# A change to a kernel

A Trainium2 kernel in Tile. Each change is traced through the code before it is run; then its result is given, and at the end why.

## The inputs

From the reference program:

~~~python
D_MODEL = 1024
BATCH = 1
SEQ = 256
DEPTH = 2
GRID_W = 64
CTX_LEN = 256
ROPE_THETA = 10000.0
NORM_EPS = 1e-6
SUBLN_EPS = 1e-5
LN_EPS = 1e-5
Q_BLOCK = 128
A_GROUPS = 8
A_WIDTH = D_MODEL // 2
A_GROUP_DIM = A_WIDTH // A_GROUPS
A_CHUNK = 128
B_HEADS = 4
B_HEAD_DIM = 64
B_V_DIM = 2 * B_HEAD_DIM
B_WIDTH = B_HEADS * B_V_DIM
B_QK = B_HEADS * 2 * B_HEAD_DIM
EVEN_IN = 3 * A_WIDTH + 2 * B_QK + 2 * B_WIDTH
EVEN_MIX = A_WIDTH + B_WIDTH
EVEN_SPLITS = (A_WIDTH, 2 * A_WIDTH, 3 * A_WIDTH, 3 * A_WIDTH + B_QK,
               3 * A_WIDTH + 2 * B_QK, 3 * A_WIDTH + 2 * B_QK + B_WIDTH)
C_HEADS = 8
C_NOPE = 128
C_ROPE = 64
C_V = 128
C_Q_RANK = 256
C_KV_RANK = 128
C_WIDTH = C_HEADS * C_V
ODD_IN = C_Q_RANK + C_KV_RANK + C_ROPE + C_WIDTH
ODD_SPLITS = (C_Q_RANK, C_Q_RANK + C_KV_RANK, C_Q_RANK + C_KV_RANK + C_ROPE)
N_EVEN = (DEPTH + 1) // 2
N_ODD = DEPTH // 2
F32 = jnp.float32
GLA_HEADS = 4
GLA_VW = D_MODEL // 2
GLA_DV = GLA_VW // GLA_HEADS
GLA_LORA = 16
def setup_inputs(seed=0):
    out = dict(first_inputs(seed))
    for name, value in second_inputs(seed + 1).items():
        if name != "x":
            out[name + "_2"] = value
    return out
def setup_inputs(seed=0):
    import zlib
    import numpy as np
    out = dict(_drawn_inputs(seed))
    spreads = {}
    factors = {'norm_w': 4.775,
     'ada_b': 3.534,
     'a_bs': 7.172,
     'a_ln_w': 7.886,
     'a_ln_b': 8.0,
     'b_lq1': 4.838,
     'b_lk1': 2.781,
     'b_lq2': 200.0,
     'b_lk2': 4.395,
     'b_subln_w': 6.906,
     'c_q_norm_w': 8.0,
     'c_kv_norm_w': 8.0,
     'gla_a_b_2': 4.827,
     'gla_norm_g_2': 4.761,
     'rwkv_w2_2': 8.0,
     'rwkv_a0_2': 3.099,
     'rwkv_k_k_2': 3.323,
     'rwkv_lnx_g_2': 2.803,
     'rwkv_lnx_b_2': 4.949}
    for name, (base, spread) in spreads.items():
        noise = np.random.default_rng([zlib.crc32(name.encode()), seed]).standard_normal(out[name].shape)
        drawn = base * np.exp(spread * noise) if base else spread * noise
        out[name] = __import__('jax').numpy.asarray(drawn.astype(out[name].dtype))
    for name, factor in factors.items():
        out[name] = (out[name] * factor).astype(out[name].dtype)
    return out
~~~

## The kernel

This version passes the check below. Parts that the changes do not touch are left out, as marked.

~~~python
import math
from contextlib import ExitStack, contextmanager
import numpy as np
import concourse.bass as bass
import concourse.bacc as bacc
import concourse.tile as tile
from concourse import mybir
from concourse.bass_utils import run_bass_kernel_spmd
F32 = mybir.dt.float32
F32R = mybir.dt.float32r
U32 = mybir.dt.uint32
F16 = mybir.dt.float16
AF = mybir.ActivationFunctionType
ALU = mybir.AluOpType
AX = mybir.AxisListType
PSUM = bass.MemoryType.PSUM
NOSYNC = mybir.DependencyInfo(mybir.DependencyClass.NoSync, mybir.DependencyReason.DATA)
P = 128
D = 1024
KB = 8
T = 256
def bc(ap, axis, n):
    shape = list(ap.shape)
    shape.insert(axis, n)
    return ap.unsqueeze(axis).to_broadcast(shape)
# ... lines 26 to 31 stand in the diff
MA = (0,)
MC = (0, 1, 3, 4, 6, 7)
MP = (1, 4, 7)
T0 = 1
HP = (1, 0, 1)
BS = 1
class After:
    def __init__(self, K, engine):
        self.K, self.engine = K, engine
    def __getattr__(self, op):
        def issue(*a, **k):
            r = getattr(self.engine, op)(*a, **k)
            self.K.tc.add_manual_dep(r.ins, self.K.lo_ins.name, NOSYNC, reason="weights before routing")
            return r
        return issue
class Halves:
    def __init__(self, *tiles):
        self.tiles = tiles
    def __getitem__(self, at):
        p, k, ts = at
        return self.tiles[k // 4][p, k % 4, ts]
class Ctx:
    def __init__(self, tc, i, o, st):
        self.tc, self.nc, self.i, self.o = tc, tc.nc, i, o
        pool = lambda name, bufs=1, **k: st.enter_context(tc.tile_pool(name=name, bufs=bufs, **k))
        self.cp = pool("cp")
        self.wp = pool("wp")
        self.ps = {}
        self.chain, self.last = False, None
        self.n_lo = 0
        self.held, self.holds = 0, {}
# ... lines 63 to 72 left out
        self.fc = self.cp.tile([P, KB], F32, name="fc")
        self.zero = self.cp.tile([P, KB], F32, name="zero")
# ... lines 75 to 77 left out
    def mm(self, *a, **k):
        ins = self.nc.tensor.matmul(*a, **k).ins
        if self.chain:
            if self.last is not None:
                self.tc.add_manual_dep(ins, self.last.name, NOSYNC, reason="order of the tensor engine")
            self.last = ins
# ... lines 84 to 87 left out
    def acc(self, name="acc"):
        return self.bank("acc", name)
    def aux(self, name="aux"):
        return self.bank("aux", name)
    @contextmanager
    def psum(self, **banks):
        with ExitStack() as st:
            old = dict(self.ps)
            for k, n in banks.items():
                self.ps[k] = st.enter_context(self.tc.tile_pool(name="ps_" + k, bufs=n, space=PSUM, reuse_waits="tile"))
            yield
            self.ps = old
# ... lines 100 to 103 left out
    def split(self, src, cols=1024):
        hi = self.wp.tile([P, 1024], F32R, tag="hi", name="hi", bufs=3)
        lo = self.wp.tile([P, 1024], F32R, tag="lo", name="lo", bufs=3)
        self.n_lo += 1
        e = self.nc.gpsimd if self.pool_lo and self.n_lo % self.pool_lo == 0 or self.held and HP[-self.held] else self.nc.vector
        self.split_to(hi[:, :cols], lo[:, :cols], src[:, :cols], e)
        return hi, lo
    def split_to(self, hi, lo, src, e=None):
        nc = self.nc
        nc.scalar.copy(hi, src)
        e = e or nc.vector
        self.lo_ins = e.tensor_sub(lo, src, hi.bitcast(F32)).ins
# ... lines 116 to 120 left out
    def unit(self, src, cols=1024):
        with self.tc.high_priority(AHEAD):
            return self.split(self.raw(src, cols), cols)
# ... lines 124 to 129 left out
    def to_fm(self, src, xh, xl, pool, mul, add):
        nc = self.nc
        for k in range(0, KB, 2):
# ... lines 133 to 146 left out
    def gemm_tm(self, xh, xl, tts, src, nchunk, evac, use="acc", us=(0, 1)):
        mm = self.nc.tensor.matmul
        for c in range(nchunk):
            acc = {}
            for u in us:
                hi, lo = self.unit(src[c, u])
                for tt in tts:
                    if u == us[0]:
                        acc[tt] = self.bank(use if isinstance(use, str) else use[tt], "acc")
                    a = acc[tt][:, :256]
                    ts = slice(tt * P, tt * P + P)
                    for k in range(4):
                        kk = u * 4 + k
                        ws = slice(k * 256, k * 256 + 256)
                        mm(a, xh[:, kk, ts], hi[:, ws], start=kk == us[0] * 4, stop=False)
                        mm(a, xh[:, kk, ts], lo[:, ws], start=False, stop=False)
                        mm(a, xl[:, kk, ts], hi[:, ws], start=False, stop=kk == us[-1] * 4 + 3)
                    if u == us[-1]:
                        evac(c, tt, a)
    def gemm_tm_steps(self, xh, xl, tts, src, evac):
        mm = self.nc.tensor.matmul
        units = [self.unit(src[u]) for u in range(2)]
        for tt in tts:
            a = self.acc()[:, :256]
            ts = slice(tt * P, tt * P + P)
            for kk in range(KB):
                hi, lo = units[kk // 4]
                ws = slice(kk % 4 * 256, kk % 4 * 256 + 256)
                mm(a, xh[:, kk, ts], hi[:, ws], start=kk == 0, stop=False)
                mm(a, xh[:, kk, ts], lo[:, ws], start=False, stop=False)
                mm(a, xl[:, kk, ts], hi[:, ws], start=False, stop=kk == 7)
                if kk % 2 and kk < 7:
                    yield
            evac(tt, a)
            yield
    def gemm_fm(self, xh, xl, cols, src, n, evac):
        for _ in self.gemm_fm_steps(xh, xl, cols, src, n, evac):
            pass
    def gemm_fm_steps(self, xh, xl, cols, src, n, evac):
        mm = self.nc.tensor.matmul
        w = cols.stop - cols.start
        for m in range(n):
            hi, lo = self.unit(src[m])
            a = self.acc()[:, :w]
            for k in range(KB):
                ws = slice(k * P, k * P + P)
                mm(a, hi[:, ws], xh[:, k, cols], start=k == 0, stop=False)
                mm(a, hi[:, ws], xl[:, k, cols], start=False, stop=False)
                mm(a, lo[:, ws], xh[:, k, cols], start=False, stop=k == KB - 1)
                if k < KB - 1:
                    yield
            evac(m, a)
# ... lines 199 to 244 left out
        cos, sin = half_tables(dim)
        c["rope_" + n] = np.stack([np.tile(cos.T, (P // (dim // 2), 1)),
                                   np.tile(np.concatenate([-sin.T, sin.T]), (P // dim, 1))], 1)
        c["perm_" + n] = swap_matrix(dim)
    c["later"] = b > a
    c["iota"] = np.tile(np.arange(P, dtype=np.float32), (P, 1))
    one2 = np.zeros((1, 32), np.float32)
    one2[0, :2] = 1.0
    c["one2"] = one2
    c = {k: np.ascontiguousarray(v, dtype=np.float32) for k, v in c.items()}
    for k in ("lev", "later"):
        c[k] = c[k].astype(np.uint32)
    return c
def tm_units(w):
    k, n = w.shape
    return w.reshape(2, 4, P, n // 256, 256).transpose(3, 0, 2, 1, 4).reshape(n // 256, 2, P, 1024)
def fm_units(w):
    k, n = w.shape
    return w.reshape(k // P, P, n // P, P).transpose(2, 1, 0, 3).reshape(n // P, P, k)
def cols_pf(v):
    return v.reshape(-1, P).T
def layout(I):
    L = {}
    L["x"] = I["x"].reshape(2, P, D)
    L["ctx"] = I["ctx"].reshape(2, P, D)
    ct = np.zeros((P, KB, 32), np.float32)
    ct[:, :, 0] = I["c"].reshape(KB, P).T
    ct[:, :, 1] = I["c_ctx"].reshape(KB, P).T
    L["ct"] = ct
    L["ada_w"] = np.stack([tm_units(I["ada_w"][l]) for l in range(2)])
    L["ada_b"] = I["ada_b"]
# ... lines 276 to 281 stand in the diff
    L["bs"] = I["a_bs"][0].T
    L["aln"] = np.stack([I["a_ln_w"][0], I["a_ln_b"][0]])
    L["lam"] = np.stack([I[k][0] for k in ("b_lq1", "b_lk1", "b_lq2", "b_lk2")])
    L["subln"] = I["b_subln_w"]
    L["ev_out"] = tm_units(I["even_w_out"][0])
    w = I["odd_w_in"][0]
    L["od_q"] = tm_units(w[:, :256])
    L["od_kv"] = fm_units(w[:, 256:384])
    L["od_kr"] = fm_units(np.concatenate([w[:, 384:448]] * 2, 1))
    L["od_z"] = fm_units(w[:, 448:])
    L["qnw"] = np.concatenate([cols_pf(I["c_q_norm_w"][0]), cols_pf(I["c_kv_norm_w"][0])], 1)
    w = I["c_wq_b"][0].reshape(2, P, 8, 192)
    w = np.concatenate([w[..., :P].reshape(2, P, 1024), w[..., P:].reshape(2, P, 512)], -1)
    L["wq"] = w.reshape(2, P, 3, 512).transpose(2, 1, 0, 3).reshape(3, P, 1024)
    w = I["c_wkv_b"][0].reshape(P, 8, 2, P)
    L["wkv"] = w.transpose(2, 0, 1, 3).reshape(2, P, 1024)
    L["od_out"] = tm_units(I["odd_w_out"][0])
    L["final_w"] = I["final_w"][None]
    L["final_wc"] = cols_pf(I["final_w"])
    w = I["even_w_in_2"][0]
    rw = 1552
    z = lambda n: np.zeros((D, n), np.float32)
    lora = np.concatenate([w[:, rw + 1536:rw + 1600], w[:, 1536:1552], z(48), w[:, rw + 1600:rw + 1696], z(32)], 1)
    L["e2_lora"] = fm_units(lora)
    L["e2_fm"] = np.concatenate([fm_units(w[:, rw + 512 * j:rw + 512 * j + 512]) for j in range(3)])
    L["e2_tm"] = tm_units(w[:, :1536])
    mu = I["rwkv_mu_2"][0]
    pad = lambda v, n: np.concatenate([v, np.zeros((n,) + v.shape[1:], np.float32)])
    L["mu"] = np.concatenate([cols_pf(mu[:1536]), pad(mu[1536:1600], 64)[:, None], pad(mu[1600:], 32)[:, None]], 1)
    rows = lambda v, at: pad(np.concatenate([np.zeros((at,) + v.shape[1:], np.float32), v]), P - at - v.shape[0])
    L["lw"] = np.concatenate([rows(I["rwkv_w2_2"][0], 0), rows(I["rwkv_a2_2"][0], 32), rows(I["rwkv_g2_2"][0], 0),
                              rows(I["gla_a_w2_2"][0], 64)], 1)
    L["w0"] = np.concatenate([I["rwkv_w0_2"], I["gla_a_b_2"]], 1)
    L["rcol"] = np.concatenate([cols_pf(v) for v in (I["rwkv_a0_2"][0], I["rwkv_k_k_2"][0], I["rwkv_k_a_2"][0],
                                                     I["rwkv_r_k_2"][0].reshape(-1), I["rwkv_lnx_g_2"][0],
# ... lines 317 to 328 left out
    L["peer_k"] = skz.reshape(2, P, 2048)
    L["peer_u"] = I["peer_u_2"].reshape(2, P, P, KB, P).transpose(0, 2, 4, 3, 1).reshape(2, P, P, D)
    L["peer_v"] = I["peer_v_2"].reshape(2, P, P, D).transpose(0, 2, 1, 3)
# ... lines 332 to 335 left out
def bcast_rows(ap, n=P):
    return ap.to_broadcast([n, ap.shape[-1]])
def body(tc, i, o, tap=None):
    with ExitStack() as st:
        K = Ctx(tc, i, o, st)
        nc = K.nc
        tap = tap or (lambda name, ap: None)
        xres = K.cp.tile([P, 2, D], F32, name="xres")
        first_block(K, xres, tap)
        second_block(K, xres, tap)
def ada(K, pool, sT, one2, layer, part, c):
    nc = K.nc
    a = K.bank("ext", "ada")
# ... lines 349 to 361 left out
def first_block(K, hl, tap):
    tc, nc, i = K.tc, K.nc, K.i
    mm = nc.tensor.matmul
    with ExitStack() as st:
        fp = st.enter_context(tc.tile_pool(name="fp", bufs=1))
        hc = fp.tile([P, 2, D], F32, name="hc")
        ht = [hl[:, 0, :], hl[:, 1, :], hc[:, 0, :], hc[:, 1, :]]
        sm = fp.tile([P, 64], F32, name="sm")
        sT = fp.tile([P, KB, 32], F32, name="sT")
        nc.sync.dma_start(sT, i["ct"])
        for t in range(2):
            nc.sync.dma_start(ht[t], i["x"][t])
            nc.sync.dma_start(ht[2 + t], i["ctx"][t])
# ... lines 375 to 380 left out
        nw = fp.tile([P, 2, KB], F32, name="nw")
# ... lines 382 to 387 left out
        s1 = fp.tile([P, 2, KB, 2], F32, name="s1")
        sh = fp.tile([P, 2, KB, 2], F32, name="sh")
        gate = fp.tile([P, 2, D], F32, name="gate")
        gate1 = fp.tile([P, D], F32, name="gate1")
        nc.scalar.activation(sT, sT, AF.Silu)
        def emit_ada(layer, part, c, R, after):
            def mm(*a, **k):
                ins = nc.tensor.matmul(*a, **k).ins
                if after is not None:
                    tc.add_manual_dep(ins, after.name, NOSYNC, reason="not to wait for the copy")
            if part < 2:
                ps = K.bank("ext", "adat")
# ... lines 400 to 408 left out
            else:
                ps = K.bank("ext", "adag")
# ... lines 411 to 413 left out
                if layer == 0:
                    nc.scalar.copy(gate[:, :, w], ps.rearrange("p (j d) -> p j d", j=2))
                else:
                    nc.scalar.copy(gate1[:, w], ps[:, :256])
        def ada_steps(pool, layer, parts):
            prev = None
            for c in range(4):
                for part in parts:
                    R, last = ada(K, pool, sT, one2, layer, part, c)
                    if prev:
                        emit_ada(*prev, last)
                    prev = layer, part, c, R
                    yield
            emit_ada(*prev, None)
        def rms_stats(src, n, rcol, eps, junk):
            nc.scalar.activation(junk, src, AF.Square, accum_out=sm[:, rcol:rcol + 1])
            nc.vector.tensor_scalar(sm[:, rcol:rcol + 1], sm[:, rcol:rcol + 1], 1.0 / n, eps, op0=ALU.mult, op1=ALU.add)
            K.rpow(sm[:, rcol:rcol + 1], sm[:, rcol:rcol + 1])
        def normalise(pool, done):
            xn = pool.tile([P, 4, D], F32, name="xn")
            for t in range(4):
                if done:
                    K.holds["p"] = rms_chunks(t)
                else:
                    rms_stats(ht[t], D, t, 1e-6, xn[:, t, :])
            for j in range(4):
                w = slice(j * 256, j * 256 + 256)
                for t in range(4):
                    if t % 2:
                        nc.scalar.mul(xn[:, t, w], ht[t][:, w], sm[:, t:t + 1])
                    else:
                        v = nc.vector.tensor_scalar(xn[:, t, w], ht[t][:, w], sm[:, t:t + 1], None, op0=ALU.mult).ins
                        if done and t >= TH:
                            K.behind(v, var[0])
                        K.holds["v"] = v
            K.held = HN if done else 0
            return xn
        def transposed(xn, k):
            ps = K.aux("xnT")
            for t in range(4):
                nc.tensor.transpose(ps[:, t * P:t * P + P], xn[:, t, k * P:k * P + P], K.ident)
            return ps
        def modulate(pool, layer, k, src, xh, xl):
            y = pool.tile([P, 512], F32, tag="mody", name="mody", bufs=2)
            for c in range(2):
                w = slice(c * T, c * T + T)
                g, b = s1[:, layer, k, c:c + 1], sh[:, layer, k, c:c + 1]
                if k % 3 == 2 or layer and k in MA:
                    nc.scalar.activation(y[:, w], src[:, w], AF.Identity, bias=b, scale=g)
                else:
                    v = nc.vector.tensor_scalar(y[:, w], src[:, w], g, b, op0=ALU.mult, op1=ALU.add).ins
                    if layer and k == HV:
                        K.holds["v"] = v
                    if not (layer and k in MC):
                        nc.scalar.activation(xh[:, k, w], src[:, w], AF.Identity, bias=b, scale=g)
            if k % 3 == 2 or layer and k in MC + MA:
                nc.scalar.copy(xh[:, k, :], y)
            e = nc.gpsimd if (k in MP if layer else k % 3 == 1) else nc.vector
            e.tensor_sub(xl[:, k, :], y, xh[:, k, :].bitcast(F32))
        var = [None]
        def rms_chunks(t):
            v = sm[:, t:t + 1]
            nc.vector.reduce_sum(v, sq4[:, t, :], axis=AX.X)
            var[0] = nc.vector.tensor_scalar(v, v, 1.0 / D, 1e-6, op0=ALU.mult, op1=ALU.add).ins
            return K.rpow(v, v).ins
        def square(t, c, pool):
            jk = pool.tile([P, 256], F32, tag="sqj", name="sqj", bufs=1)
            nc.scalar.activation(jk, ht[t][:, c * 256:c * 256 + 256], AF.Square, accum_out=sq4[:, t, c:c + 1])
        xp = st.enter_context(tc.tile_pool(name="xp", bufs=1))
        def xhl():
            return (xp.tile([P, KB, 512], F32R, tag="xh", name="xh"), xp.tile([P, KB, 512], F32R, tag="xl", name="xl"))
        def rope_fm(dst, src, sp):
            ps = K.aux("rot")
            mm(ps[:, :T], permax, src, start=True, stop=True)
            t1 = sp.tile([P, T], F32, tag="ropet", name="ropet", bufs=1)
            t2 = sp.tile([P, T], F32, tag="ropeu", name="ropeu", bufs=1)
            nc.gpsimd.tensor_mul(t1, src, rope[:, 0, :])
            nc.vector.tensor_mul(t2, ps[:, :T], rope[:, 1, :])
# ... lines 492 to 512 stand in the diff
            for k in range(KB):
                modulate(f2, 1, k, transposed(xn, k), xh, xl)
        with tc.tile_pool(name="f3", bufs=1, reuse_waits="tile") as f3:
            nc.sync.dma_start(K.fc, i["final_wc"])
            odd_layer(K, f3, xh, xl, xhl, ht, hc, rope_fm, gate1, square, tap)
        for t in range(2):
            K.holds["p"] = rms_chunks(t)
        for j in range(4):
            w = slice(j * 256, j * 256 + 256)
# ... lines 522 to 532 stand in the diff
    fa_ = ExitStack()
    fa = fa_.enter_context(tc.tile_pool(name="fa", bufs=1, reuse_waits="tile"))
    V = fa.tile([P, 4, 512], F32, name="V")
    ws = fa.tile([P, 8, P], F32, name="ws")
# ... lines 537 to 552 stand in the diff
        nc.vector.bn_stats(st6, V[:, t, :])
        nc.vector.bn_aggr(stat[:, t, 0:2], st6)
        nc.vector.tensor_scalar(stat[:, t, 1:2], stat[:, t, 1:2], 1e-5, None, op0=ALU.add)
        K.rpow(stat[:, t, 2:3], stat[:, t, 1:2])
        nc.vector.tensor_scalar(V[:, t, :], V[:, t, :], stat[:, t, 0:1], stat[:, t, 2:3], op0=ALU.subtract, op1=ALU.mult)
        nc.gpsimd.tensor_mul(V[:, t, :], V[:, t, :], aln[:, 0, :])
        nc.gpsimd.tensor_add(V[:, t, :], V[:, t, :], aln[:, 1, :])
    def mix_groups():
        for g in range(8):
            w = slice(g * 64, g * 64 + 64)
            ps = K.aux("mixed")[:, :256].rearrange("p (t d) -> p t d", t=4)
            mm(ps, ws[:, g, :], V[:, :, w], start=True, stop=True)
            nc.vector.scalar_tensor_tensor(U[:, :, w], ps, bs[:, g:g + 1], U[:, :, w], op0=ALU.add, op1=ALU.mult)
    def evac(c, t, a):
        seg, cc = divmod(c, 2)
        s = slice(cc * 256, cc * 256 + 256)
        if seg == 0:
            nc.scalar.activation(V[:, t, s], a, AF.Gelu)
            if cc == 1:
                gate_tile(t)
        elif seg == 1:
            nc.scalar.activation(U[:, t, s], a, AF.Gelu)
        elif seg == 2:
            z = f1.tile([P, 256], F32, tag="z", name="z", bufs=3)
            if c in FILL:
                nc.scalar.activation(z, a, AF.Tanh, scale=0.5)
                nc.vector.scalar_tensor_tensor(U[:, t, s], z, 1.0, U[:, t, s], op0=ALU.add, op1=ALU.mult)
                nc.vector.scalar_tensor_tensor(U[:, t, s], a, 0.5, U[:, t, s], op0=ALU.mult, op1=ALU.mult)
            else:
                nc.scalar.activation(z, a, AF.Silu)
                nc.vector.tensor_mul(U[:, t, s], U[:, t, s], z)
        elif seg == 3:
            nc.scalar.activation(ZB[:, t, s], a, AF.Silu)
            nc.vector.scalar_tensor_tensor(ZB[:, t, s].rearrange("p (h d) -> p h d", d=P),
                                           ZB[:, t, s].rearrange("p (h d) -> p h d", d=P), 0.8,
                                           bc(subln, 1, 2), op0=ALU.mult, op1=ALU.mult)
# ... lines 589 to 597 stand in the diff
            ada_step()
    nc.scalar.activation(lm[:, 0:2], lm[:, 0:2], AF.Exp)
    nc.vector.tensor_sub(lm[:, 2:3], lm[:, 0:1], lm[:, 1:2])
    nc.vector.tensor_scalar(lm[:, 2:3], lm[:, 2:3], 0.2, -1.0, op0=ALU.add, op1=ALU.mult)
    fa_.close()
    fb = tc.tile_pool(name="fb", bufs=1, reuse_waits="tile")
    fb_ = ExitStack()
    fb = fb_.enter_context(fb)
    heads = fb.tile([P, 2, 4, 512], F32R, name="heads")
    Q = [fb.tile([P, 2, 512], F32R, name="Q%d" % j) for j in range(2)]
    Kt = [fb.tile([P, 2, 2, 512], F32R, name="Kt%d" % j) for j in range(2)]
    H = [slice(0, 64), slice(64, 128)]
    def evac_qk(m, a):
        h = m % 4
        y = fb.tile([P, 512], F32, tag="qk", name="qk", bufs=2)
        nc.scalar.copy(y, a)
        rope_fm([(y[:, :T], slice(0, P))], y[:, :T], fb)
        for r in range(2):
            u, v = H[r], H[1 - r]
            if m < 4:
                q = Q[h % 2][:, r]
                nc.scalar.copy(q[u], y[u])
                nc.vector.tensor_sub(q[v], y[u], q[u].bitcast(F32))
            else:
                k, l = Kt[h % 2][:, r, 0], Kt[h % 2][:, r, 1]
                nc.scalar.copy(k[u], y[u])
                nc.vector.tensor_sub(l[u], y[u], k[u].bitcast(F32))
                if PK > 0:
                    nc.gpsimd.tensor_copy(k[v], k[u].bitcast(F32))
                else:
                    nc.scalar.copy(k[v], y[u])
# ... lines 629 to 632 left out
    ps_.close()
    ps_.enter_context(K.psum(**PS1))
    sc = fb.tile([P, 4, 4, 8], F32, name="sc")
    po = {}
    def scores(t, h):
# ... lines 638 to 643 left out
        for m in range(2):
            for j in range(2):
                mm(ps[m], Q[h % 2][:, m, t * P:t * P + P], Kt[h % 2][:, m, j, ks], start=j == 0, stop=j == 1)
            if t < 2:
                nc.vector.reduce_max(s4[:, m:m + 1], ps[m], axis=AX.X)
        if t >= 2:
            nc.vector.reduce_max(s4[:, 0:2], bank.rearrange("p (m k) -> p m k", m=2), axis=AX.X)
# ... lines 651 to 656 left out
        nc.vector.scalar_tensor_tensor(s4[:, 5:6], s4[:, 5:6], lm[:, 2:3], s4[:, 2:3], op0=ALU.mult, op1=ALU.mult)
# ... lines 658 to 673 left out
    def finish(h):
# ... lines 675 to 682 left out
        for t in range(4):
            nc.vector.scalar_tensor_tensor(ZB[:, t, w], po[h][:, t * P:t * P + P], sv[:, t, 6:7], ZB[:, t, w], op0=ALU.mult, op1=ALU.mult)
        mix_T(ZB, h, heads[:, 0], heads[:, 1])
    def mix_T(src, j, hi, lo):
# ... lines 687 to 689 left out
        K.split_to(hi[:, j, :], lo[:, j, :], ps)
    def project(h):
        for m in (4 + h, h):
            yield from K.gemm_fm_steps(xh, xl, slice(0, 512), i["ev_fm"][m:m + 1], 1, lambda _, a, m=m: evac_qk(m, a))
    for _ in project(0):
        pass
    done, at = [0], [0]
    def ahead():
        for h in range(1, 4):
            for j, _ in enumerate(project(h)):
# ... lines 700 to 702 left out
        for c in FILL:
            yield from K.gemm_tm_steps(xh, xl, range(4), i["ev_tm"][c], lambda t, a: evac(c, t, a))
    ahead = ahead()
    prev = None
    for h in range(4):
        while done[0] < h:
            next(ahead)
        for t in range(4):
            if (h, t) in ADA2:
                ada_step()
            e = scores(t, h)
            at[0] += 1
            for _ in range(GA[h]):
                next(ahead, None)
# ... lines 717 to 721 left out
            for _ in range(GB[h]):
                next(ahead, None)
    for _ in ahead:
        pass
    values(*prev)
    uh, ul = xhl()
    for j in range(4):
        mix_T(U, j, uh, ul)
    finish(3)
    def evac_out(c, t, a):
        s = slice(c * 256, c * 256 + 256)
        tmp = f1.tile([P, 256], F32, tag="z", name="z", bufs=3)
        nc.vector.tensor_mul(tmp, a, gate[:, t // 2, s])
        e = nc.vector if c == 3 else nc.gpsimd
        e.tensor_add(ht[t][:, s], ht[t][:, s], tmp)
        square(t, c, f1)
    K.gemm_tm(Halves(uh, heads[:, 0]), Halves(ul, heads[:, 1]), range(4), i["ev_out"], 4, evac_out, use=OUT)
    ps_.close()
    fb_.close()
def odd_layer(K, f3, xh, xl, xhl, ht, hc, rope_fm, gate1, square, tap):
    nc, i = K.nc, K.i
    mm = nc.tensor.matmul
# ... lines 744 to 763 left out
    ps_ = ExitStack()
    ps_.enter_context(K.psum(aux=4, acc=4))
    K.gemm_tm(xh, xl, range(2), i["od_q"], 1, evac_q)
# ... lines 767 to 778 left out
        mm(ps, K.ones, sq, start=True, stop=True)
# ... lines 780 to 784 left out
    def evac_kr(m, a):
        y = f3.tile([P, 512], F32, tag="y5", name="kr", bufs=2)
        nc.scalar.copy(y, a)
        rope_fm([(y[:, :T], slice(0, P))], y[:, :T], f3)
        K.split_to(Kr[:, 0], Kr[:, 1], y)
    K.gemm_fm(xh, xl, slice(0, 512), i["od_kr"], 1, evac_kr)
    def gates(m):
        def evac(_, a):
            nc.scalar.activation(Z[:, m, :], a, AF.Tanh, scale=0.5)
            nc.vector.scalar_tensor_tensor(Z[:, m, :], Z[:, m, :], 1.0, a, op0=ALU.add, op1=ALU.mult)
        K.gemm_fm(xh, xl, slice(0, T), i["od_z"][m:m + 1], 1, evac)
    def queries(m, hi, lo):
        a = K.acc()[:, :T]
        for k in range(2):
            w = slice(k * 512 + m % 4 * P, k * 512 + m % 4 * P + P)
            mm(a, hi[:, w], cqh[:, k, :], start=k == 0, stop=False)
            mm(a, hi[:, w], cql[:, k, :], start=False, stop=False)
            mm(a, lo[:, w], cqh[:, k, :], start=False, stop=k == 1)
# ... lines 803 to 807 left out
        rope_fm([(y, slice(0, P))], y, f3)
# ... lines 809 to 815 left out
    for n in range(6):
        if n % 2 == 0:
            wq = K.unit(i["wq"][(n // 2 + 2) % 3])
# ... lines 819 to 821 left out
    wk, wv = [K.unit(i["wkv"][u]) for u in range(2)]
# ... lines 823 to 829 left out
    def vals(t, j):
        a = K.acc()
        ts = slice(t * P, t * P + P)
        w = slice(j * 512, j * 512 + 512)
        mm(a, ckh[:, ts], wv[0][:, w], start=True, stop=False)
        mm(a, ckh[:, ts], wv[1][:, w], start=False, stop=False)
        mm(a, ckl[:, ts], wv[0][:, w], start=False, stop=True)
        nc.scalar.copy(Vv[:, t, w], a)
    ps_.close()
    ps_.enter_context(K.psum(**PS2))
# ... lines 840 to 846 left out
    def scores(h, t):
        ts = slice(t * P, t * P + P)
# ... lines 849 to 853 left out
        for j in range(2):
            mm(ps, Qr[:, h, ts], Kr[:, j], start=False, stop=j == 1)
        v = s4[:, h, t]
        nc.vector.reduce_max(v[:, 0:1], ps, axis=AX.X)
# ... lines 858 to 888 left out
    def evac_out(c, t, a):
# ... lines 890 to 892 left out
        nc.vector.tensor_add(ht[t][:, s], ht[t][:, s], tmp)
        square(t, c, f3)
    K.gemm_tm(xh, xl, range(2), i["od_out"], 4, evac_out, use=OU)
    ps_.close()
ALPHA = float((2 * 2) ** 0.25)
class Norm:
    def __init__(self, K, xres, n):
        nc = K.nc
        self.K, self.xres, self.n = K, xres, n
        tile_ = lambda shape, name: K.cp.tile(shape, F32, tag=name, name=name)
        self.gc, self.st, self.mv = tile_([P, 2 * KB], "lngc"), tile_([P, 2, 4, 6], "lnst"), tile_([P, 2, 4], "lnmv")
        nc.sync.dma_start(self.gc, K.i["lnc"][n])
    def load(self, g):
        self.g = g
        for j in range(2):
            self.K.nc.sync.dma_start(g[:, j, :], bcast_rows(self.K.i["ln"][self.n, j:j + 1, :]))
    def partial(self, t, w, acc):
        v = self.xres[:, t, w]
        self.K.nc.vector.scalar_tensor_tensor(v, v, ALPHA, acc, op0=ALU.mult, op1=ALU.add)
    def residual(self, t, w, acc, scale=ALPHA):
# ... lines 913 to 944 left out
    def apply(self, pool, xh, xl):
        nc, xres, mv, gc = self.K.nc, self.xres, self.mv, self.gc
        self.K.held, self.K.holds = HELD, {"v": self.shift, "p": self.root}
# ... lines 948 to 952 left out
        self.K.to_fm(lambda t: xres[:, t, :], xh, xl, pool, gc[:, :KB], gc[:, KB:])
# ... lines 954 to 959 left out
def second_block(K, xres, tap):
    tc, nc, i = K.tc, K.nc, K.i
    with ExitStack() as st:
        xp = st.enter_context(tc.tile_pool(name="xp2", bufs=1))
        def xhl():
            return (xp.tile([P, KB, T], F32R, tag="xh2", name="xh2"), xp.tile([P, KB, T], F32R, tag="xl2", name="xl2"))
# ... lines 966 to 968 left out
        ln, evac = norm(0)
        xh, xl = xhl()
        with tc.tile_pool(name="sw", bufs=1, reuse_waits="tile") as sw, K.psum(acc=4, aux=4):
            K.to_fm(lambda t: xres[:, t, :], xh, xl, sw, K.fc, K.zero)
            fw = sw.tile([P, D], F32, name="fw")
            nc.sync.dma_start(fw, bcast_rows(i["final_w"]))
            for t in range(2):
                nc.gpsimd.tensor_mul(xres[:, t, :], xres[:, t, :], fw)
        with tc.tile_pool(name="s0", bufs=1, reuse_waits="tile") as s0:
            mh, ml = even_mixer_2(K, s0, xh, xl, xhl, ln, tap)
        with K.psum(acc=4, aux=4):
            K.gemm_tm(mh, ml, range(2), i["e2_out"], 4, lambda c, t, a: ln.residual(t, slice(c * 256, c * 256 + 256), a, 1.0), us=(1,))
        pre, (ln, _) = ln, norm(1)
        with tc.tile_pool(name="p0", bufs=1, reuse_waits="tile") as p0:
            peer(K, p0, xres, 0, *xhl(), ln, tap, pre)
        pre, (ln, evac) = ln, norm(2)
        with tc.tile_pool(name="s3", bufs=1, reuse_waits="tile") as s3:
            mh, ml = dsa_mixer(K, s3, *xhl(), xhl, tap, pre)
        with K.psum(acc=4, aux=4):
            K.gemm_tm(mh, ml, range(2), i["o2_out"], 4, evac)
        pre, (ln, _) = ln, norm(3)
        with tc.tile_pool(name="p1", bufs=1, reuse_waits="tile") as p1:
            peer(K, p1, xres, 1, *xhl(), ln, tap, pre)
def dsa_mixer(K, sp, xh, xl, xhl, tap, pre=None):
    nc, i = K.nc, K.i
    mm = nc.tensor.matmul
# ... lines 995 to 1000 left out
    ps_ = ExitStack()
    ps_.enter_context(K.psum(acc=2, po=2, aux=3, ext=1))
    if pre:
        with K.tc.tile_pool(name="fm3", bufs=1, reuse_waits="tile") as fm:
# ... lines 1005 to 1022 left out
    K.pool_lo = 4
    K.gemm_tm(xh, xl, range(2), i["o2_tm"], 1, evac_v)
    if pre:
        pre.gain()
    def evac(m, a):
        n = "a" if m < 9 else "i"
        y = sp.tile([P, T], F32, tag="y", name="y", bufs=3)
        nc.scalar.copy(y, a)
        ps = K.bank("ext", "rot")
        mm(ps[:, :T], perm[n], y, start=True, stop=True)
        u = sp.tile([P, T], F32, tag="u", name="u", bufs=2)
        nc.gpsimd.tensor_mul(y, y, rope[n][:, 0, :])
        nc.vector.tensor_mul(u, ps[:, :T], rope[n][:, 1, :])
        if m < 10:
            d = Q[:, m, :] if m < 8 else (Kt if m == 8 else Ki)
            nc.vector.tensor_add(d, y, u)
        else:
            for r in range(2):
                hs = slice(r * 64, r * 64 + 64)
                nc.vector.tensor_add(Qi[hs, 2 * (m - 10) + r, :], y[hs], u[hs])
    def project(m):
        K.gemm_fm(xh, xl, slice(0, T), i["o2_fm"][m:m + 1], 1, lambda _, a: evac(m, a))
    bias = []
    def select(t):
        w = (t + 1) * P
        ts = slice(t * P, t * P + P)
        sc = sp.tile([P, T], F32, tag="score", name="score", bufs=2)[:, :w]
        for h in range(8):
            ps = K.aux("ix")
            mm(ps[:, :w], Qi[:, h, ts], Ki[:, :w], start=True, stop=True)
# ... lines 1053 to 1060 left out
        for _ in range(8):
# ... lines 1062 to 1068 left out
    mh, ml = xhl()
    st = sp.tile([P, 2, 8, 4], F32, name="st")
    scale = 128.0 ** -0.5
    def attend(t, g):
        w = (t + 1) * P
        ts = slice(t * P, t * P + P)
        pr = []
        for q in range(4):
            h = 4 * g + q
            ps = K.bank("po", "lg")
            mm(ps[:, :w], Q[:, h, ts], Kt[:, :w], start=True, stop=True)
# ... lines 1080 to 1082 left out
            nc.vector.reduce_max(v[:, 0:1], e, axis=AX.X)
# ... lines 1084 to 1096 left out
        K.split_to(mh[:, 4 * g:4 * g + 4, ts], ml[:, 4 * g:4 * g + 4, ts], po.rearrange("p (q s) -> p q s", q=4))
# ... lines 1098 to 1107 left out
    ps_.close()
    K.pool_lo = 0
    return mh, ml
ADA_STEPS = range(10)
PS1 = dict(acc=2, s=2, aux=2, po=1, ext=1)
# ... lines 1113 to 1115 left out
PS2 = dict(acc=4, aux=2, po=2)
# ... lines 1117 to 1133 left out
def peer(K, pool, xres, layer, xh, xl, ln, tap, pre=None):
    nc, i = K.nc, K.i
    mm = K.mm
# ... lines 1137 to 1145 left out
    S = [carve(2048) for _ in range(2)]
# ... lines 1147 to 1150 left out
    pa_.enter_context(K.psum(acc=3))
    px_.enter_context(K.psum(aux=5))
    if pre:
        with K.tc.tile_pool(name="fm%d" % layer, bufs=1, reuse_waits="tile") as fm:
# ... lines 1155 to 1157 left out
    gp = gp_.enter_context(K.tc.tile_pool(name="gate%d" % layer, bufs=1, reuse_waits="tile"))
# ... lines 1159 to 1181 left out
    def route(t):
        sm = small[t]
        m, ix = sm["m"], sm["ix"].bitcast(U32)
# ... lines 1185 to 1188 left out
        cand = sm["cand"]
# ... lines 1190 to 1194 left out
        best, pos = sm["best"], sm["pos"].bitcast(U32)
# ... lines 1196 to 1199 left out
        pa, pb, px = sm["pa"], sm["pb"], sm["px"]
# ... lines 1201 to 1218 left out
        z = sm["z"]
# ... lines 1220 to 1222 left out
        V.reduce_sum(z[:, 8:16], b3, axis=AX.X)
# ... lines 1224 to 1226 left out
        h16 = sm["pos"].bitcast(F16)[:, :P]
        V.tensor_copy(h16, best)
        V.tensor_copy(sm["gh"], h16)
        V.tensor_sub(best, best, sm["gh"])
# ... lines 1231 to 1233 left out
        for c, (p, o) in enumerate(((pa, "i1"), (pb, "i2"))):
# ... lines 1235 to 1242 left out
            V.tensor_reduce(sm[o].rearrange("p (h s) -> p h s", h=8), eq, axis=AX.X, op=ALU.add)
            yield 2.2
        ps = K.aux("it")
        for n, src in enumerate((sm["i1"], sm["i2"], sm["gh"], best)):
# ... lines 1247 to 1263 left out
    def gate(t, n):
# ... lines 1265 to 1275 left out
    U = {}
    def h_block(b, between=None, ahead=0):
        for j in range(b, min(b + ahead + 1, P)):
            if j not in U:
                U[j] = K.unit(i["peer_u"][layer, j])
        hi, lo = U.pop(b)
        a = K.acc("h")[:, :T]
        for k in range(KB):
            ws = slice(k * P, k * P + P)
            mm(a, hi[:, ws], xh[:, k, :], start=k == 0, stop=False)
            mm(a, hi[:, ws], xl[:, k, :], start=False, stop=False)
            mm(a, lo[:, ws], xh[:, k, :], start=False, stop=k == KB - 1)
# ... lines 1288 to 1297 left out
    def out_block(op, acc, *blocks):
        ops = []
        for b in blocks:
            hi, lo = K.unit(i["peer_v"][layer, b])
# ... lines 1302 to 1304 left out
            ops.append((b, hi, lo, ch, cl))
        order = [(0, j, x) for x in ops for j in range(2)] + [(1, j, x) for j in range(2) for x in ops]
        for t, j, (b, hi, lo, ch, cl) in order:
            ts = slice(t * P, t * P + P)
            w = slice(j * 512, j * 512 + 512)
            mm(acc[t][j], ch[:, ts], hi[:, w], start=b == 0, stop=False)
            mm(acc[t][j], ch[:, ts], lo[:, w], start=False, stop=False)
            mm(acc[t][j], cl[:, ts], hi[:, w], start=False, stop=b == P - 1)
    with pa_:
        with px_:
# ... lines 1315 to 1319 left out
            def between(k):
                if n < start:
                    return
                for _ in range(HOTS.count(k)):
# ... lines 1324 to 1326 left out
                for _ in range(GATES.count(k)):
                    if td[0] < T and td[1] - td[0] >= LEAD:
                        gate(td[0], n)
                        td[0] += 1
            K.chain, K.last = True, None
            while td[0] < T:
# ... lines 1333 to 1338 left out
                while bg and budget > 0:
                    c = next(bg[0], None)
# ... lines 1341 to 1347 left out
        tap("n", n)
# ... lines 1349 to 1352 left out
        with K.psum(aux=4), K.tc.tile_pool(name="out%d" % layer, bufs=1, reuse_waits="tile") as op:
# ... lines 1354 to 1377 left out
def even_mixer_2(K, sp, xh, xl, xhl, ln, tap):
    nc, i = K.nc, K.i
    mm = nc.tensor.matmul
# ... lines 1381 to 1405 left out
    nc.sync.dma_start(gnorm, bcast_rows(i["gnorm"]))
    nc.vector.tensor_scalar(gnorm, gnorm, 0.5, None, op0=ALU.mult)
    ps_, mem_ = ExitStack(), ExitStack()
    ps_.enter_context(K.psum(acc=4, aux=4))
    pp = mem_.enter_context(K.tc.tile_pool(name="prep", bufs=1, reuse_waits="tile"))
# ... lines 1411 to 1481 left out
    def rwkv_f(f, r, k, v):
# ... lines 1483 to 1492 left out
        kk, kp, sq = kk4[:, f, :], tmp("kp"), tmp("sq")
# ... lines 1494 to 1496 left out
        nc.gpsimd.tensor_mul(at, kk, Wx)
# ... lines 1498 to 1500 left out
        nc.gpsimd.tensor_mul(kk, kk, ag[:, f, :])
        nc.vector.tensor_mul(Bt[:, f, :], kk, iW)
# ... lines 1503 to 1508 left out
        for t in range(2):
            ts = slice(t * P, t * P + P)
            ps = K.aux("tok")
            for n, src in enumerate((at[:, ts], Bt[:, f, ts], Kt[:, f, ts], v[:, ts])):
# ... lines 1513 to 1518 left out
    for n, m in enumerate((4, 5, 6, 7, 0, 8, 1, 9, 2, 10, 3, 11)):
        K.gemm_fm(xh, xl, slice(0, T), i["e2_fm"][m:m + 1], 1, lambda _, a, m=m: evac_rw(m, a))
        if n == 0:
            low_rank()
    ps_.close()
    mem_.close()
    ps_.enter_context(K.psum(acc=3, aux=2, po=2, ext=1))
    dp = mem_.enter_context(K.tc.tile_pool(name="delta", bufs=1, reuse_waits="tile"))
# ... lines 1527 to 1530 left out
    XX = dp.tile([P, 4, 512], F32, name="XX")
    X = [quad(XX[:, j, :]) for j in range(4)]
# ... lines 1533 to 1538 left out
    def system(j, t, g):
        ts = slice(t * P, t * P + P)
        N = dp.tile([P, 4, P], F32, tag="N", name="N", bufs=2)
        pn = K.acc("N")
        for q in range(4):
# ... lines 1544 to 1547 left out
            mm(ps[:, :256], Bt[:, f, ts], ar, start=True, stop=True)
            mm(ps[:, 256:], Kt[:, f, ts], ar, start=True, stop=True)
# ... lines 1550 to 1553 left out
            mm(pn[:, q * P:q * P + P], AR[:, f, t, hh, 0, :], Bt[:, f, ts], start=True, stop=True)
        nc.vector.tensor_tensor(N, quad(pn), bc(nmask, 1, 4), op=ALU.mult)
        nc.gpsimd.tensor_copy(X[j], bc(K.ident, 1, 4))
        nc.vector.copy_predicated(X[j], bc(lev[:, 0, 0, :], 1, 4), N)
# ... lines 1558 to 1564 left out
    def level(l):
        for j in range(4):
            p1 = K.aux("t1")
            for q in range(4):
                mm(p1[:, q * P:q * P + P], NT[j][:, q, :], X[j][:, q, :], start=True, stop=True)
            nc.scalar.copy(T1[j], quad(p1))
        for j in range(4):
            if l < 5:
# ... lines 1573 to 1575 left out
                nc.vector.copy_predicated(X[j], bc(lev[:, l, 0, :], 1, 4), quad(p2))
# ... lines 1577 to 1587 left out
        py = K.acc("yv")
# ... lines 1589 to 1641 left out
        py = K.aux("ys")
# ... lines 1643 to 1654 left out
    bank = lambda n: K.bank("ext", n)
    def evac_gla(c, t, a):
# ... lines 1657 to 1660 left out
        elif c == 1:
# ... lines 1662 to 1681 left out
            ts = slice(t * P, t * P + P)
            v = ps.rearrange("p (n f s) -> p n f s", n=2, f=2)
            for hh in range(2):
                hs = slice(hh * 64, hh * 64 + 64)
                nc.scalar.copy(qT[hs, :, hh, ts], v[hs, 0])
            nc.scalar.copy(kT[:, :, ts], v[:, 1])
# ... lines 1688 to 1714 left out
    def gla_out(t):
        po = K.bank("po", "go")
        pa = bank("gA")
        for h in range(4):
            f, hh = divmod(h, 2)
            ts = slice(t * P, t * P + P)
            mm(pa[:, h * P:h * P + P], kT[:, f, ts], qT[:, f, hh, ts], start=True, stop=True)
# ... lines 1722 to 1737 left out
    mh, ml = xhl()
# ... lines 1739 to 1748 left out
    def group_norm(t):
        ts = slice(t * P, t * P + P)
# ... lines 1751 to 1768 left out
        nc.vector.tensor_mul(v, quad(ps), G[:, :, ts])
        nc.vector.tensor_add(v, v, BN[:, :, ts])
        K.split_to(mh[:, 4:8, ts], ml[:, 4:8, ts], v)
    def out_half():
        K.pool_lo = PLO
        K.gemm_tm(mh, ml, range(2), i["e2_out"], 4, lambda c, t, a: ln.partial(t, slice(c * 256, c * 256 + 256), a), use=OH, us=(0,))
    def gla_gemm():
        K.gemm_tm(xh, xl, range(2), i["e2_tm"], 6, evac_gla, use="po")
# ... lines 1777 to 1806 left out
    K.pool_lo = PLO2
    group_norm(1)
    ps_.close()
    mem_.close()
    return mh, ml
def kernel(**inputs):
# ... lines 1813 to 1820 left out
    return r.results[0]["out_0"].reshape(1, T, D)
~~~

## The check

Each version is built for the chip and then run in the instruction-level simulator with its race detector on. The run must end, and the outputs must be finite and agree with the reference within bounds. A version can fail by a data race, a semaphore race, a deadlock, NaN or inf, wrong values, a read of memory that it has not written, or a refusal by the build. The simulator fills memory that was never written with NaN and refuses most reads of bytes that still belong to an earlier tile. Tile gives a tile its slot at its first write; tiles of one tag take their slots in the order in which the code first writes them, while other ready work may be reordered; a deadlock over slots is found when the kernel is built.

## Change 1, to the kernel above

~~~diff
--- before.py
+++ after.py
@@ -26,6 +26,7 @@
 AHEAD = 300
 HELD = 3
 HF = 3
+PS0 = dict(acc=4, aux=2, ext=2)
 HN = 3
 HV = 1
 TH = 2
@@ -276,6 +277,7 @@
     L["norm_w"] = np.stack([cols_pf(I["norm_w"][l]) for l in range(2)])
     w = I["even_w_in"][0]
     seg = lambda j: w[:, 512 * j:512 * j + 512]
+    L["ev_first"] = seg(1).reshape(4, 2, P, 512).transpose(0, 2, 1, 3).reshape(4, P, 1024)
     L["ev_tm"] = np.concatenate([tm_units(seg(j)) for j in (1, 0, 2, 6, 5)])
     L["ev_fm"] = np.concatenate([fm_units(seg(j)) for j in (3, 4)])
     L["ws"] = I["a_ws"][0].transpose(2, 0, 1)
@@ -492,21 +494,36 @@
             for d, r in dst:
                 nc.vector.tensor_add(d, t1[r], t2[r])
         xh, xl = xhl()
-        with tc.tile_pool(name="f0", bufs=1, reuse_waits="tile") as f0, K.psum(aux=4, ext=4):
-            xn = normalise(f0, False)
-            xt = f0.tile([P, KB, 512], F32, name="xt")
-            for k in range(KB):
-                nc.scalar.copy(xt[:, k, :], transposed(xn, k))
-            for _ in ada_steps(f0, 0, (0, 1)):
-                pass
-            for k in range(KB):
-                modulate(f0, 0, k, xt[:, k, :], xh, xl)
+        def begin(xt, acc, evac):
+            def product(kk, hi, lo):
+                ws = slice(kk % 2 * 512, kk % 2 * 512 + 512)
+                for t in range(4):
+                    ts = slice(t * P, t * P + P)
+                    mm(acc[t], xh[:, kk, ts], hi[:, ws], start=kk == 0, stop=False)
+                    mm(acc[t], xh[:, kk, ts], lo[:, ws], start=False, stop=False)
+                    mm(acc[t], xl[:, kk, ts], hi[:, ws], start=False, stop=kk == 7)
+                    if kk == 7:
+                        for c in range(2):
+                            evac(c, t, acc[t][:, c * 256:c * 256 + 256])
+            with tc.tile_pool(name="f0", bufs=1, reuse_waits="tile") as f0:
+                xn = normalise(f0, False)
+                for k in range(KB):
+                    nc.scalar.copy(xt[:, k, :], transposed(xn, k))
+                terms = ada_steps(f0, 0, (0, 1))
+                next(terms)
+                for n in range(4):
+                    next(terms)
+                    next(terms, None)
+                    unit = K.unit(i["ev_first"][n])
+                    for k in (2 * n, 2 * n + 1):
+                        modulate(f0, 0, k, xt[:, k, :], xh, xl)
+                        product(k, *unit)
         with tc.tile_pool(name="f1", bufs=1, reuse_waits="tile") as f1:
             steps = [s for l, parts in ((0, (2,)), (1, (0, 1, 2))) for s in [ada_steps(f1, l, parts)]]
             def ada_step():
                 while steps and next(steps[0], True):
                     steps.pop(0)
-            even_layer(K, f1, xh, xl, xhl, ht, sm, rope_fm, gate, ada_step, square, tap)
+            even_layer(K, f1, xh, xl, xhl, ht, sm, rope_fm, gate, ada_step, square, begin, tap)
         xh, xl = xhl()
         with tc.tile_pool(name="f2", bufs=1, reuse_waits="tile") as f2, K.psum(aux=4):
             xn = normalise(f2, True)
@@ -522,11 +539,11 @@
             K.holds["v"] = nc.vector.tensor_scalar(ht[0][:, w], ht[0][:, w], sm[:, 0:1], None, op0=ALU.mult).ins
             nc.scalar.mul(ht[1][:, w], ht[1][:, w], sm[:, 1:2])
         K.held = HF
-def even_layer(K, f1, xh, xl, xhl, ht, sm, rope_fm, gate, ada_step, square, tap):
+def even_layer(K, f1, xh, xl, xhl, ht, sm, rope_fm, gate, ada_step, square, begin, tap):
     tc, nc, i = K.tc, K.nc, K.i
     mm = nc.tensor.matmul
-    U = f1.tile([P, 4, 512], F32, name="U")
-    ZB = f1.tile([P, 4, 512], F32, name="ZB")
+    xt = f1.tile([P, 8, 512], F32, name="xt")
+    U, ZB = xt[:, :4], xt[:, 4:]
     BV = f1.tile([P, 4, 512], F32, name="BV")
     subln = f1.tile([P, P], F32, name="subln")
     lm = f1.tile([P, 8], F32, name="lm")
@@ -537,16 +554,6 @@
     bs = fa.tile([P, 8], F32, name="bs")
     aln = fa.tile([P, 2, 512], F32, name="aln")
     lamt = fa.tile([P, 4, 64], F32, name="lamt")
-    nc.sync.dma_start(ws, i["ws"])
-    nc.sync.dma_start(bs, i["bs"])
-    for j in range(2):
-        nc.sync.dma_start(aln[:, j, :], bcast_rows(i["aln"][j:j + 1, :]))
-    nc.sync.dma_start(subln, bcast_rows(i["subln"]))
-    for j in range(4):
-        nc.sync.dma_start(lamt[:, j, :], bcast_rows(i["lam"][j:j + 1, :]))
-    for j in range(2):
-        nc.vector.tensor_mul(lamt[:, 2 * j, :], lamt[:, 2 * j, :], lamt[:, 2 * j + 1, :])
-        nc.vector.reduce_sum(lm[:, j:j + 1], lamt[:, 2 * j, :], axis=AX.X)
     stat = fa.tile([P, 4, 8], F32, name="stat")
     def gate_tile(t):
         st6 = fa.tile([P, 6], F32, tag="st6", name="st6", bufs=2)
@@ -589,9 +596,21 @@
         else:
             nc.scalar.copy(BV[:, t, s], a)
     ps_ = ExitStack()
-    ps_.enter_context(K.psum(acc=4, aux=3, ext=1))
+    ps_.enter_context(K.psum(**PS0))
+    begin(xt, [K.acc() for t in range(4)], evac)
+    nc.sync.dma_start(ws, i["ws"])
+    nc.sync.dma_start(bs, i["bs"])
+    for j in range(2):
+        nc.sync.dma_start(aln[:, j, :], bcast_rows(i["aln"][j:j + 1, :]))
+    nc.sync.dma_start(subln, bcast_rows(i["subln"]))
+    for j in range(4):
+        nc.sync.dma_start(lamt[:, j, :], bcast_rows(i["lam"][j:j + 1, :]))
+    for j in range(2):
+        nc.vector.tensor_mul(lamt[:, 2 * j, :], lamt[:, 2 * j, :], lamt[:, 2 * j + 1, :])
+        nc.vector.reduce_sum(lm[:, j:j + 1], lamt[:, 2 * j, :], axis=AX.X)
     for c in (c for c in range(10) if c not in FILL):
-        K.gemm_tm(xh, xl, range(4), i["ev_tm"][c:c + 1], 1, lambda _, t, a, c=c: evac(c, t, a))
+        if c > 1:
+            K.gemm_tm(xh, xl, range(4), i["ev_tm"][c:c + 1], 1, lambda _, t, a, c=c: evac(c, t, a))
         if c == 3:
             mix_groups()
         if c in ADA_STEPS:
~~~

### Trace

1. Hunks in diff order.
 - `PS0 = dict(acc=4, aux=2, ext=2)`: 8 PSUM banks.
 - `L["ev_first"]`: new DRAM input [4, 128, 1024], cut from `seg(1)`.
 - `first_block`: the `f0` block becomes `begin(xt, acc, evac)`. It does normalise, transposes into `xt`, ada steps, modulate, and a product into four full-bank accumulators. `begin` is passed to `even_layer`.
 - `even_layer` signature: gains `begin`. `U` and `ZB` become halves of one `xt` [P, 8, 512] in `f1`.
 - The loads of `ws`, `bs`, `aln`, `subln`, `lamt` and the lambda products leave their place above `gate_tile`.
 - PSUM pool: becomes `PS0`. `begin(...)` is called, then the removed loads follow, then the chunk loop runs with a guard `c > 1`.

2. Banks. Acc takes 4, aux 2, ext 2: 8 of the 8 banks of 2 KiB. Each accumulator holds 512 fp32 columns = 2048 bytes, exactly one bank. The Trainium skill's PSUM page limits one matmul output to one bank, and `mm(acc[t], ..., hi[:, ws])` writes 512 columns. This is legal.

3. Do the accumulation groups disturb each other? For kk = 0 the first matmul into `acc[t]` has `start=True`. Each group owns its bank, so a start clears only its own written-bits. kk = 1..6 accumulate, and kk = 7 ends with `stop`. Matmuls of other groups between them land in other banks.

4. Layout of `ev_first`. `reshape(4, 2, P, 512)` gives row = 256n + 128j + p, and `transpose(0, 2, 1, 3)` gives [n, p, j, col]. Unit n therefore holds rows of kk = 2n at columns 0..511 and kk = 2n+1 at 512..1023. `ws = slice(kk % 2 * 512, ...)` picks these: kk = 0 takes unit 0 first half, kk = 5 unit 2 second half, kk = 7 unit 3 second half. It matches `xh[:, kk, ts]`. Old chunks c = 0, 1 came from `seg(1)` through `ev_tm`, so `evac(c, t, acc[t][:, c*256:...])` for c = 0, 1 gives the same columns of V.

5. Ada terms. Eight (c, part) pairs yield eight times, and each step emits the previous pair. The first `next` does ada(0,0). For n = 0, the two `next`s do ada(0,1) with emit(0,0), and ada(1,0) with emit(0,1). Both parts of c = 0 are then emitted, ahead of modulate for k = 0, 1. For n = 1 the emits are (1,0) and (1,1). For n = 3, the first `next` does ada(3,1) with emit(3,0). The second runs out of the loop, does `emit_ada(*prev, None)` for (3,1), and returns the default. Each 256-column part covers two k's, so `s1` and `sh` are traced as written before they are read. The emit's inner lines are left out.

6. `xt` aliasing. `U, ZB = xt[:, :4], xt[:, 4:]`. All 8 rows are written by `nc.scalar.copy(xt[:, k, :], ...)` and read by modulate inside `begin`. `U` is first written by `evac` at c = 2 and `ZB` later, both after those reads in program order and on the same tile, so Tile's tracking of accesses orders them. The k axis has 8 slots, matching KB = 8.

7. PSUM lifetimes. `[K.acc() for t in range(4)]` uses all four acc slots. Inside `begin` the transposes use aux and the ada work uses ext, so nothing asks for a fifth acc. Later `gemm_tm` chunks take an acc slot when the Gelu reads of `evac` are done.

8. SBUF. `f0` now lives while `f1` and `fa` are open: xn 16 KiB plus two `mody` slots of 2 KiB and the ada pieces. `xt` moved from `f0` and replaces U and ZB at equal size. The total cannot be formed because `cp` and `wp` are partly left out.

9. Moved loads: who writes each tile before its first read?
 - `ws`, `bs`: read in `mix_groups` at c == 3, after the loads.
 - `subln`: read in `evac` at seg 3, inside the loop, after the loads.
 - `lamt`, `lm`: read after the loop.
 - `aln`: read in `gate_tile`, by `nc.gpsimd.tensor_mul(V[:, t, :], V[:, t, :], aln[:, 0, :])` and `nc.gpsimd.tensor_add(..., aln[:, 1, :])`.

10. When does `gate_tile` first run? `evac` has `if seg == 0: ... if cc == 1: gate_tile(t)`. `begin` calls `evac(c, t, ...)` with c = 0, 1 at kk == 7. For c = 1, `divmod(1, 2)` is (0, 1), so seg = 0 and cc = 1: `gate_tile(0)` through `gate_tile(3)` are all issued inside `begin`. In the old code they ran from the chunk loop, after the `aln` loads.

11. Is there any other write of `aln` before that? The printed `aln` lines are the tile() call, the two reads, and `nc.sync.dma_start(aln[:, j, :], bcast_rows(i["aln"][j:j + 1, :]))`. The last now stands below `begin(xt, [K.acc() for t in range(4)], evac)`. The guard `if c > 1` removes the later pass, so `gate_tile` never runs after the load.

12. Could Tile put the load first? Dependencies follow traced order. The multiply is traced first, so the DMA is a write after a read and must wait behind it. No reordering lets the load precede. On every schedule the four multiplies read an `aln` that nothing has written.

13. What about `V` and `stat` in the same function? `V` is written by both Gelu halves before `bn_stats`, and `stat` by `bn_aggr` before its reads. Only `aln` lacks a writer.

14. Weighing. Layout, banks, ada order and aliasing hold in the printed lines. The one certain fault is the read of `aln` before its load. It is met first as a read of memory never written. NaN in V would follow only if that read were let through, and a refusal at build over a tile without a slot is a lesser possibility. The forecast is failure by a read of unwritten memory.

Verdict before the run: it reads memory that it has not written, or goes out of bounds (chance of passing: 3 in 100).

### Result

The version read memory that it had not written, or went out of bounds.

~~~text
RuntimeError: Attempt to read data for sbuf tensor aln_120 (id: 36) accessed memory that's uninitialized
~~~

## Trying a fix

Steps 9 to 12 found this fault, and step 14 forecast this form of failure: `aln_120` (id: 36) in the message is the tile `aln`, read by `gate_tile` inside `begin`. Its two loads must be traced before `begin`; the other moved loads may stay behind.

~~~diff
--- before.py
+++ after.py
@@ -598,9 +598,9 @@
     ps_ = ExitStack()
     ps_.enter_context(K.psum(**PS0))
+    for j in range(2):
+        nc.sync.dma_start(aln[:, j, :], bcast_rows(i["aln"][j:j + 1, :]))
     begin(xt, [K.acc() for t in range(4)], evac)
     nc.sync.dma_start(ws, i["ws"])
     nc.sync.dma_start(bs, i["bs"])
-    for j in range(2):
-        nc.sync.dma_start(aln[:, j, :], bcast_rows(i["aln"][j:j + 1, :]))
     nc.sync.dma_start(subln, bcast_rows(i["subln"]))
     for j in range(4):
~~~

Both rows of `aln` are now written before `gate_tile` reads them, and Tile makes the Pool instructions wait for those loads. No tile or bank is added, and the failing version was already built, so its space fitted. `ws`, `bs`, `subln` and `lamt` are still loaded before their first reads. What remains is a fault that the stop hid, such as wrong values from the halves of `xt` or from left-out lines. A pass is likely. Chance of passing: 90 in 100.

The patched version passed the check.

The run confirms that the patch cures the fault: the `aln` loads are now traced ahead of the gate reads, and the version passes (not run on a chip). "must be traced before `begin`" is too strict: a place inside `begin` ahead of the `evac` at `kk == 7` would also do. The patch gives up only the place of two `aln` loads behind `begin`; in the printed lines no other moved load stands behind a read of its tile.

## Why change 1 failed

Tile keeps a read and a write of the same bytes in traced order, so a load that stands below a read waits behind that read and cannot fill the tile for it. This rests on the code's order and the message. Before change 1 the loads stood above `gate_tile` and the chunk loop, which protected the gate lines.

A chip would be harmed too: by the code, `V` would be scaled and shifted by whatever bytes lay there (not run).

The trace in hindsight. Steps 10 to 12 decided it, and they hold.

Step 9 is false in one item: "`lamt`, `lm`: read after the loop." The printed reads of `lamt` are the moved `tensor_mul` and `reduce_sum`, before the loop and after its own loads; only `lm` is read after it.

Step 5 rested in part on the left-out lines of `emit_ada`, step 8 on left-out pools, and step 9 takes chunk 3 to run in the loop although `FILL` is left out.

The result settles step 14's doubt: the version built, and the checker stopped at an unwritten read. The patched version keeps the bank plan, the `ev_first` layout and the `xt` aliasing, and the check accepts them.

To carry over. When an early stage takes over a callback such as `evac`, follow what that callback calls and check that each tile it reads is written, in traced order, ahead of that read at the point where the callback now runs, not only above the old loop.
